# A change to a kernel

A Trainium2 kernel in Tile. Each change is traced through the code before it is run; then its result is given, and at the end why.

## The inputs

From the reference program:

~~~python
D_MODEL = 2048
BATCH = 1
SEQ = 256
DEPTH = 2
A_HEADS = 16
A_KV_HEADS = 2
A_HEAD_DIM = 64
WINDOW = 128
B_HEADS = 8
B_HEAD_DIM = 128
CONV_K = 4
DN_CHUNK = 64
C_WIDTH = D_MODEL
C_GROUPS = 8
C_CHUNK = 128
C_GROUP_DIM = C_WIDTH // C_GROUPS
D_FF = -(-8 * D_MODEL // (3 * 256)) * 256
EPS = 1e-6
A_Q = A_HEADS * A_HEAD_DIM
A_KV = A_KV_HEADS * A_HEAD_DIM
B_W = B_HEADS * B_HEAD_DIM
EVEN_IN = A_Q + 2 * A_KV + 4 * B_W + 2 * B_HEADS
MIX_OUT = A_Q + B_W
EVEN_SPLITS = [int(s) for s in np.cumsum([A_Q, A_KV, A_KV, 3 * B_W, B_W, B_HEADS])]
DEPTH_2 = 1
MIX_W = D_MODEL
ATT_W = MIX_W // 2
HEAD_DIM = 128
N_ATT_HEADS = ATT_W // HEAD_DIM
CONV_W = MIX_W // 4
CONV_TAPS = 3
POOL_W = MIX_W - ATT_W - CONV_W
POOL_WINDOWS = (2, 4, 8, 16)
POOL_GROUP = POOL_W // len(POOL_WINDOWS)
Q_BLOCK = 128
LN_EPS = 1e-5
DEEPNORM_ALPHA = (2 * DEPTH_2) ** 0.25
DEEPNORM_BETA = (8 * DEPTH_2) ** -0.25
IN_W = sum(IN_WIDTHS)
_drawn_inputs = setup_inputs
def setup_inputs(seed=0):
    out = dict(first_inputs(seed))
    for name, value in second_inputs(seed + 1).items():
        if name != "x":
            out[name + "_2"] = value
    return out
def setup_inputs(seed=0):
    import zlib
    import numpy as np
    out = dict(_drawn_inputs(seed))
    spreads = {}
    factors = {'even_dt_bias': 5.907,
     'even_sinks': 2.96,
     'odd_ln_g': 3.348,
     'odd_ln_b': 8.0,
     'b_f_2': 30.072,
     'pool_scale_2': 4.581,
     'ln_b_2': 2.761}
    for name, (base, spread) in spreads.items():
        noise = np.random.default_rng([zlib.crc32(name.encode()), seed]).standard_normal(out[name].shape)
        drawn = base * np.exp(spread * noise) if base else spread * noise
        out[name] = __import__('jax').numpy.asarray(drawn.astype(out[name].dtype))
    for name, factor in factors.items():
        out[name] = (out[name] * factor).astype(out[name].dtype)
    return out
~~~

## The kernel

This version passes the check below. Parts that the changes do not touch are left out, as marked.

~~~python
from contextlib import ExitStack
import numpy as np
import concourse.bass as bass
import concourse.tile as tile
from concourse import mybir
from concourse._compat import with_exitstack
F32 = mybir.dt.float32
F32R = mybir.dt.float32r
AF = mybir.ActivationFunctionType
ALU = mybir.AluOpType
AX = mybir.AxisListType
P = 128
D = 2048
T = 256
NT = 2
KT = D // P
DFF = 5632
EPS = 1e-6
LN_EPS = 1e-5
ALPHA = 2.0 ** 0.25
NEG = -1e30
COLS = {}
# ... lines 23 to 29 left out
NCOLS = _off
ROWS = {"dt": (0, 8), "alog": (8, 8), "sinks": (16, 16), "b_f": (32, 8)}
NROWS = 40
C_IDENT, C_TRIU, C_ONES, C_MKT, C_CAUS, C_PREV = range(6)
POOL_WIN = (2, 4, 8, 16)
@with_exitstack
def kernel_body(
    ctx: ExitStack, tc: tile.TileContext,
    x, cols_d, rows_d, const_d, lvl_d, band_d,
    even_w_in, even_w_out, odd_w_in, odd_w_out, ws_d, ln_g1, ln_b1,
    w_gate, w_up, w_down, fin_row, w_in2, w_out2, pool_w, ln_g2, ln_b2, out, dbg=None,
):
    nc = tc.nc
    const = ctx.enter_context(tc.tile_pool(name="const", bufs=1))
    wrp = ctx.enter_context(tc.tile_pool(name="wrp", bufs=4))
    wsp = ctx.enter_context(tc.tile_pool(name="wsp", bufs=4))
    heap = ctx.enter_context(tc.tile_pool(name="heap", bufs=25))
    tmp = ctx.enter_context(tc.tile_pool(name="tmp", bufs=8))
    small = ctx.enter_context(tc.tile_pool(name="small", bufs=4))
    accp = ctx.enter_context(tc.tile_pool(name="accp", bufs=4, space=bass.MemoryType.PSUM))
    psp = ctx.enter_context(tc.tile_pool(name="psp", bufs=4, space=bass.MemoryType.PSUM))
    def H(name, dt=F32):
        return heap.tile([P, 1024], dt, tag="h", name=name)
    def TMP(name, dt=F32):
        return tmp.tile([P, 512], dt, tag="t", name=name)
    def PS(name):
        return psp.tile([P, 512], F32, tag="ps", name=name)
    def SM(name, w):
        return small.tile([P, w], F32, tag=f"{name}", name=name)
    def v3(ap, a):
        return ap.rearrange("p (a b) -> p a b", a=a)
    def bc_in(ap2, n, m):
        return ap2.unsqueeze(2).to_broadcast([P, n, m])
    def bc_mid(ap2, n, m):
        return ap2.unsqueeze(1).to_broadcast([P, n, m])
    cst = const.tile([P, 6, P], F32, name="cst")
    h = const.tile([P, NT, D], F32, name="h")
    cols = const.tile([P, NCOLS], F32, name="cols")
    rows = const.tile([P, NROWS], F32, name="rows")
    eps6 = const.tile([P, 1], F32, name="eps6")
    eps5 = const.tile([P, 1], F32, name="eps5")
    nc.vector.memset(eps6, EPS)
    nc.vector.memset(eps5, LN_EPS)
    nc.scalar.dma_start(out=cst, in_=const_d)
    xv = x[0].rearrange("(t p) c -> p t c", p=P)
    for nb in range(4):
        nc.sync.dma_start(out=h[:, :, nb * 512:(nb + 1) * 512], in_=xv[:, :, nb * 512:(nb + 1) * 512])
    nc.scalar.dma_start(out=cols, in_=cols_d)
    nc.scalar.dma_start(out=rows, in_=rows_d.partition_broadcast(P))
    ident = cst[:, C_IDENT, :]
    triu = cst[:, C_TRIU, :]
    ones = cst[:, C_ONES, :]
    def col(name, i=0, w=1):
        o = COLS[name][0] + i
        return cols[:, o:o + w]
    def row(name):
        o, w = ROWS[name]
        return rows[:, o:o + w]
    def wchunk(W, row0, nk, n0, nc_):
        raw = wrp.tile([P, 4, 512], F32, tag="raw", name="raw")
        nc.sync.dma_start(
            out=raw[:, :nk, :nc_],
            in_=W[row0:row0 + nk * P, n0:n0 + nc_].rearrange("(k p) n -> p k n", p=P),
        )
        res = []
        for i in range(0, nk, 2):
            n = min(2, nk - i)
            hi = wsp.tile([P, 2, 512], F32R, tag="whi", name="whi")
            lo = wsp.tile([P, 2, 512], F32R, tag="wlo", name="wlo")
            nc.scalar.copy(out=hi[:, :n, :nc_], in_=raw[:, i:i + n, :nc_])
            nc.vector.tensor_tensor(
                out=lo[:, :n, :nc_], in0=raw[:, i:i + n, :nc_],
                in1=hi[:, :n, :nc_].bitcast(F32), op=ALU.subtract,
            )
            for j in range(n):
                res.append((hi[:, j, :nc_], lo[:, j, :nc_]))
        return res
    def mm3(acc, xhi, xlo, whi, wlo, first, last):
        nc.tensor.matmul(acc, lhsT=xhi, rhs=whi, start=first, stop=False)
        nc.tensor.matmul(acc, lhsT=xhi, rhs=wlo, start=False, stop=False)
        nc.tensor.matmul(acc, lhsT=xlo, rhs=whi, start=False, stop=last)
    def linear(xT, W, n0, nc_, rows4, evac):
        acc = [accp.tile([P, 512], F32, tag="acc", name="acc") for _ in range(NT)]
        n4 = len(rows4)
        for c in range(n4):
            ws = wchunk(W, rows4[c], 4, n0, nc_)
            hi_t, lo_t = (v3(a, 4) for a in xT[c])
            for k in range(4):
                for t in range(NT):
                    ts_ = slice(t * P, (t + 1) * P)
                    mm3(acc[t][:, :nc_], hi_t[:, k, ts_], lo_t[:, k, ts_], *ws[k],
                        c == 0 and k == 0, c == n4 - 1 and k == 3)
        for t in range(NT):
            evac(t, acc[t][:, :nc_])
    def linear_small(xT, W, n0, nc_, evac):
        raw = small.tile([P, KT, 16], F32, tag="sraw", name="sraw", bufs=1)
        hi = small.tile([P, KT, 16], F32R, tag="shi", name="shi", bufs=1)
        lo = small.tile([P, KT, 16], F32R, tag="slo", name="slo", bufs=1)
        nc.scalar.dma_start(
            out=raw[:, :, :nc_], in_=W[:, n0:n0 + nc_].rearrange("(k p) n -> p k n", p=P))
        nc.scalar.copy(out=hi[:, :, :nc_], in_=raw[:, :, :nc_])
        nc.vector.tensor_tensor(out=lo[:, :, :nc_], in0=raw[:, :, :nc_],
                                in1=hi[:, :, :nc_].bitcast(F32), op=ALU.subtract)
        for t in range(NT):
            acc = PS("accs")
            for k in range(KT):
                hi_t, lo_t = (v3(a, 4) for a in xT[k // 4])
                ts_ = slice(t * P, (t + 1) * P)
                mm3(acc[:, :nc_], hi_t[:, k % 4, ts_], lo_t[:, k % 4, ts_],
                    hi[:, k, :nc_], lo[:, k, :nc_], k == 0, k == KT - 1)
            evac(t, acc[:, :nc_])
    def tsplit(src, scale, dst):
        hi_t, lo_t = (v3(a, 4) for a in dst)
        for j in range(0, 4, 2):
            ps = PS("pst")
            pv = v3(ps, 2)
            for i in range(2):
                for t in range(NT):
                    nc.tensor.transpose(pv[:, i, t * P:(t + 1) * P], src(j + i, t), ident)
            if scale is None:
                nc.scalar.copy(out=hi_t[:, j:j + 2, :], in_=pv)
                nc.vector.tensor_tensor(out=lo_t[:, j:j + 2, :], in0=pv,
                                        in1=hi_t[:, j:j + 2, :].bitcast(F32), op=ALU.subtract)
            else:
                for i in range(2):
                    s = scale(j + i)
                    nc.scalar.activation(out=hi_t[:, j + i, :], in_=pv[:, i, :], func=AF.Copy, scale=s)
                    nc.vector.scalar_tensor_tensor(
                        out=lo_t[:, j + i, :], in0=pv[:, i, :], scalar=s,
                        in1=hi_t[:, j + i, :].bitcast(F32), op0=ALU.mult, op1=ALU.subtract)
    class Norm:
        def __init__(self, gname):
            self.g = gname
            self.ssq = small.tile([P, NT, 4], F32, tag="ssq", name="ssq")
            self.r = small.tile([P, NT], F32, tag="r", name="r")
            self.xT = []
        def block(self, nb):
            for t in range(NT):
                junk = TMP("junk")
                nc.scalar.activation(out=junk, in_=h[:, t, nb * 512:(nb + 1) * 512], func=AF.Square,
                                     accum_out=self.ssq[:, t, nb:nb + 1])
            dst = (H("xhi", F32R), H("xlo", F32R))
            tsplit(lambda k, t: h[:, t, (nb * 4 + k) * P:(nb * 4 + k + 1) * P],
                   lambda k: col(self.g, nb * 4 + k), dst)
            self.xT.append(dst)
            if nb == 3:
                s = SM("nrm", NT)
                nc.vector.tensor_reduce(out=s, in_=self.ssq, axis=AX.X, op=ALU.add)
                nc.scalar.activation(out=s, in_=s, func=AF.Sqrt, scale=1.0 / D, bias=eps6)
                nc.vector.reciprocal(out=self.r, in_=s)
    def add_h(nb):
        def evac(t, ps):
            hs = h[:, t, nb * 512:(nb + 1) * 512]
            nc.vector.tensor_tensor(out=hs, in0=ps, in1=hs, op=ALU.add)
        return evac
    R16 = [512 * c for c in range(4)]
    def ffn(li, nrm, nxt):
        xT, r = nrm.xT, nrm.r
        hT = {}
        def gate_up(j):
            sg, hid = {}, {}
            def ev_gate(t, ps):
                sg[t] = TMP("sg")
                nc.scalar.activation(out=sg[t], in_=ps, func=AF.Silu, scale=r[:, t:t + 1])
            def ev_up(t, ps):
                hid[t] = TMP("hid")
                nc.vector.scalar_tensor_tensor(out=hid[t], in0=ps, scalar=r[:, t:t + 1],
                                               in1=sg[t], op0=ALU.mult, op1=ALU.mult)
            linear(xT, w_gate[li], j * 512, 512, R16, ev_gate)
            linear(xT, w_up[li], j * 512, 512, R16, ev_up)
            hT[j] = (H("hhi", F32R), H("hlo", F32R))
            tsplit(lambda k, t: hid[t][:, k * P:(k + 1) * P], None, hT[j])
        def down(js, last):
            for nb in range(4):
                linear([hT[j] for j in js], w_down[li], nb * 512, 512, [j * 512 for j in js], add_h(nb))
                if last:
                    nxt.block(nb)
        for j in range(5):
            gate_up(j)
        down([0, 1, 2, 3], False)
        for j in range(5, 9):
            gate_up(j)
        down([4, 5, 6, 7], False)
        for j in range(9, 11):
            gate_up(j)
        down([8, 9, 10], True)
    def even_mixer(nrm, nxt):
        xT, r = nrm.xT, nrm.r
        W = even_w_in[0]
        lvl = H("lvl")
# ... lines 220 to 222 left out
        beta = const.tile([P, 2, 8], F32, name="beta")
        g = const.tile([P, 2, 8], F32, name="g")
        gam = const.tile([P, 2, 8], F32, name="gam")
        egam = const.tile([P, 2, 8], F32, name="egam")
        elast = const.tile([P, 8], F32, name="elast")
        nalog = const.tile([P, 8], F32, name="nalog")
        nc.scalar.activation(out=nalog, in_=row("alog"), func=AF.Exp)
        def ev_ba(t, ps):
            ba = SM("ba", 16)
            nc.scalar.activation(out=ba, in_=ps, func=AF.Copy, scale=r[:, t:t + 1])
            a = SM("araw", 8)
            nc.vector.tensor_tensor(out=a, in0=ba[:, 8:16], in1=row("dt"), op=ALU.add)
            nc.scalar.activation(out=beta[:, t, :], in_=ba[:, 0:8], func=AF.Sigmoid)
            softplus(g[:, t, :], a, 8)
# ... lines 237 to 240 left out
            nc.vector.tensor_copy(out=gam[:, t, :], in_=pg[:, 0:8])
            nc.scalar.activation(out=egam[:, t, :], in_=gam[:, t, :], func=AF.Exp)
            if t == 0:
                nc.tensor.matmul(pg[:, 8:16], lhsT=ones, rhs=g[:, t, :], start=True, stop=True)
                nc.vector.tensor_tensor(out=elast, in0=pg[:, 8:16], in1=gam[:, 0, :], op=ALU.subtract)
                nc.scalar.activation(out=elast, in_=elast, func=AF.Exp)
        linear_small(xT, W, 5376, 16, ev_ba)
        obuf = [H("obuf") for _ in range(2)]
        fo = [SM(f"fo{b}", 8) for b in range(2)]
        def project(n0, w, name):
            res = [TMP(name) for _ in range(NT)]
            def evac(t, ps):
                nc.scalar.activation(out=res[t][:, :w], in_=ps, func=AF.Copy, scale=r[:, t:t + 1])
            linear(xT, W, n0, w, R16, evac)
            return res
        def conv_block(src, c0, dst):
            d3 = v3(dst, 4)
            for j in range(0, 4, 2):
                ps = PS("psc")
                pv = v3(ps, 2)
                for i in range(2):
                    for t in range(NT):
                        nc.tensor.transpose(pv[:, i, t * P:(t + 1) * P],
                                            src[t][:, (j + i) * P:(j + i + 1) * P], ident)
                y = TMP("cy")
                yv = v3(y, 2)
                for i in range(2):
                    w = [col("conv", (c0 + j + i) * 4 + a) for a in range(4)]
                    nc.scalar.activation(out=yv[:, i, :], in_=pv[:, i, :], func=AF.Copy, scale=w[3])
                    for s in (1, 2, 3):
                        nc.vector.scalar_tensor_tensor(
                            out=yv[:, i, s:], in0=pv[:, i, :T - s], scalar=w[3 - s],
                            in1=yv[:, i, s:], op0=ALU.mult, op1=ALU.add)
                nc.scalar.activation(out=d3[:, j:j + 2, :], in_=yv, func=AF.Silu)
        def sumsq(dT, name):
            sq = H("sq")
            nc.scalar.activation(out=sq, in_=dT, func=AF.Square)
            s3 = v3(sq, 4)
            ps = PS("pss")
            for c in range(2):
                for hh in range(4):
                    nc.tensor.matmul(ps[:, c * 4 + hh:c * 4 + hh + 1], lhsT=s3[:, hh, c * P:(c + 1) * P],
                                     rhs=ones[:, 0:1], start=True, stop=True)
            s = SM(name, 8)
            nc.vector.tensor_scalar(out=s, in0=ps[:, 0:8], scalar1=EPS, scalar2=None, op0=ALU.add)
            return s
        def delta(b, q, k, v):
# ... lines 288 to 306 left out
            E, LT, QK, TT, UU = H("E"), H("LT"), H("QK"), H("TT"), H("UU")
# ... lines 308 to 333 left out
            CT = {}
            def mask_level(c, l):
                ct = TMP("ct")
                nc.vector.tensor_tensor(out=v3(ct, 4), in0=v3(ch(LT, c), 4),
                                        in1=bc_mid(lvl3[:, l, :], 4, P), op=ALU.mult)
                CT[c] = v3(ct, 4)
# ... lines 340 to 376 left out
            VR = H("VR")
# ... lines 378 to 387 left out
            def solve(c, rhs):
                pu = PS("psol")
                u3 = v3(ch(UU, c), 4)
                for hh in range(4):
                    nc.tensor.matmul(pu[:, hh * P:(hh + 1) * P], lhsT=u3[:, hh, :],
                                     rhs=rhs[:, hh * P:(hh + 1) * P], start=True, stop=True)
                ut = TMP("ut")
                nc.vector.tensor_tensor(out=v3(ut, 4), in0=v3(pu, 4),
                                        in1=bc_in(dsc[:, c * 4:c * 4 + 4], 4, P), op=ALU.mult)
                return pu, ut
# ... lines 398 to 404 left out
            S = TMP("S")
# ... lines 406 to 412 left out
            for hh in range(4):
                hp = slice(hh * P, (hh + 1) * P)
                nc.vector.scalar_tensor_tensor(out=rhs1[:, hp], in0=pkS[:, hp], scalar=ng[:, hh:hh + 1],
                                               in1=rhs1[:, hp], op0=ALU.mult, op1=ALU.add)
            tq = TMP("tq")
            nc.vector.tensor_tensor(out=v3(tq, 4), in0=v3(pqS, 4), in1=bc_in(egam[:, 1, hs], 4, P), op=ALU.mult)
            _, u1 = solve(1, rhs1)
            for c, u in ((0, u0), (1, u1)):
# ... lines 421 to 426 left out
                if c == 1:
                    nc.vector.tensor_tensor(out=tq, in0=po, in1=tq, op=ALU.add)
                    src = tq
                nc.vector.tensor_tensor(out=v3(oc, 4), in0=v3(src, 4),
                                        in1=bc_in(rq[:, c * 4:c * 4 + 4], 4, P), op=ALU.mult)
                osq = TMP("osq")
                nc.scalar.activation(out=osq, in_=oc, func=AF.Square)
                nc.vector.tensor_reduce(out=fo[b][:, c * 4:c * 4 + 4], in_=v3(osq, 4), axis=AX.X, op=ALU.add)
            nc.scalar.activation(out=fo[b], in_=fo[b], func=AF.Sqrt, scale=1.0 / P, bias=eps6)
            nc.vector.reciprocal(out=fo[b], in_=fo[b])
        kb0 = project(2304, 512, "pj")
        qb0 = project(1280, 512, "pj")
        vb0 = project(3328, 512, "pj")
        delta(0, qb0, kb0, vb0)
        kb1 = project(2816, 512, "pj")
        qb1 = project(1792, 512, "pj")
        vb1 = project(3840, 512, "pj")
        delta(1, qb1, kb1, vb1)
        kva = [TMP("kva") for _ in range(NT)]
        def ev_kv(t, ps):
            k4 = kva[t][:, 0:256].rearrange("p (a d b) -> p a d b", a=2, d=2)
            src = ps[:, 0:128].rearrange("p (a b) -> p a b", a=2)
            for d in range(2):
                nc.scalar.activation(out=k4[:, :, d, :], in_=src, func=AF.Copy, scale=r[:, t:t + 1])
            nc.scalar.activation(out=kva[t][:, 256:384], in_=ps[:, 128:256], func=AF.Copy, scale=r[:, t:t + 1])
        linear(xT, W, 1024, 256, R16, ev_kv)
        kaT = TMP("kaT")
        pk = PS("pka")
        for a in range(2):
# ... lines 456 to 460 left out
        def attn(b, qa):
# ... lines 462 to 472 left out
            for t in range(NT):
                nk = P * (t + 1)
                per = 512 // nk
                py = psp.tile([P, 512], F32, tag="ps", name="py")
# ... lines 477 to 524 left out
        for b in range(2):
            attn(b, project(512 * b, 512, "pj"))
        zs = H("zs"), H("zs")
        def ev_z(b):
            def evac(t, ps):
                nc.scalar.activation(out=v3(zs[b], 2)[:, t, :], in_=ps, func=AF.Silu, scale=r[:, t:t + 1])
            return evac
        for b in range(2):
            linear(xT, W, 4352 + 512 * b, 512, R16, ev_z(b))
        for b in range(2):
            yb = H("yb")
# ... lines 536 to 540 left out
                    nc.vector.scalar_tensor_tensor(
                        out=y4[:, t, k, :], in0=o4[:, t, k, :], scalar=fo[b][:, t * 4 + k:t * 4 + k + 1],
                        in1=z4[:, t, k, :], op0=ALU.mult, op1=ALU.mult)
            yT[2 + b] = (H("yhi", F32R), H("ylo", F32R))
            tsplit(lambda k, t: y4[:, t, k, :], lambda k: col("onorm"), yT[2 + b])
        for nb in range(4):
            linear([yT[i] for i in range(4)], even_w_out[0], nb * 512, 512, R16, add_h(nb))
            nxt.block(nb)
    def softplus(dst, a, w):
        u = SM("spu", 16)[:, :w]
        v = SM("spv", 16)[:, :w]
        nc.vector.tensor_scalar(out=u, in0=a, scalar1=-1.0, scalar2=None, op0=ALU.mult)
        nc.vector.tensor_tensor(out=v, in0=u, in1=a, op=ALU.min)
        nc.scalar.activation(out=v, in_=v, func=AF.Exp)
        nc.scalar.activation(out=v, in_=v, func=AF.Ln, bias=1.0)
        nc.vector.tensor_scalar(out=u, in0=a, scalar1=0.0, scalar2=None, op0=ALU.max)
        nc.vector.tensor_tensor(out=dst, in0=u, in1=v, op=ALU.add)
    def bcast_row(src, name):
        t = [H(name) for _ in range(2)]
        for i in range(2):
            nc.scalar.dma_start(out=t[i], in_=src[i * 1024:(i + 1) * 1024].partition_broadcast(P))
        return t
    def ln_stats(src, eps, name):
        st = small.tile([P, 4, 6], F32, tag="bst", name="bst")
        for i, s in enumerate(src):
            nc.vector.bn_stats(out=st[:, i, :], in_=s)
        mv = SM(name, 2)
        nc.vector.bn_aggr(out=mv, in_=st)
        nc.scalar.activation(out=mv[:, 1:2], in_=mv[:, 1:2], func=AF.Sqrt, bias=eps)
        nc.vector.reciprocal(out=mv[:, 1:2], in_=mv[:, 1:2])
        return mv
    def odd_mixer(nrm, nxt):
        xT, r = nrm.xT, nrm.r
        W = odd_w_in[0]
# ... lines 575 to 578 left out
        def ev_v(nb):
            def evac(t, ps):
                nc.scalar.activation(out=v3(vv[nb], 2)[:, t, :], in_=ps, func=AF.Gelu, scale=r[:, t:t + 1])
            return evac
        for nb in range(4):
            linear(xT, W, 2048 + nb * 512, 512, R16, ev_v(nb))
        lg, lb = bcast_row(ln_g1, "lg"), bcast_row(ln_b1, "lb")
        for t in range(NT):
            pieces = [v3(vv[nb], 2)[:, t, :] for nb in range(4)]
            mv = ln_stats(pieces, eps6, "mv")
            nmr = SM("nmr", 1)
            nc.vector.scalar_tensor_tensor(out=nmr, in0=mv[:, 0:1], scalar=-1.0, in1=mv[:, 1:2],
                                           op0=ALU.mult, op1=ALU.mult)
            for nb in range(4):
                pc = slice((nb % 2) * 512, (nb % 2) * 512 + 512)
                nc.scalar.activation(out=pieces[nb], in_=pieces[nb], func=AF.Identity,
                                     scale=mv[:, 1:2], bias=nmr)
                nc.vector.tensor_tensor(out=pieces[nb], in0=pieces[nb], in1=lg[nb // 2][:, pc], op=ALU.mult)
                nc.vector.tensor_tensor(out=pieces[nb], in0=pieces[nb], in1=lb[nb // 2][:, pc], op=ALU.add)
        yT = {}
        for nb in range(4):
            u = [None, None]
            y = [None, None]
            def ev_u(t, ps):
                u[t] = TMP("u")
                nc.scalar.activation(out=u[t], in_=ps, func=AF.Gelu, scale=r[:, t:t + 1])
            linear(xT, W, nb * 512, 512, R16, ev_u)
            for t in range(NT):
                pm = PS("pmx")
                for gg in range(2):
                    nc.tensor.matmul(pm[:, gg * 256:(gg + 1) * 256], lhsT=v3(ws, 8)[:, nb * 2 + gg, :],
                                     rhs=v3(vv[nb], 2)[:, t, gg * 256:(gg + 1) * 256], start=True, stop=True)
                y[t] = u[t]
                for gg in range(2):
                    gsl = slice(gg * 256, (gg + 1) * 256)
                    nc.vector.scalar_tensor_tensor(out=y[t][:, gsl], in0=pm[:, gsl],
                                                   scalar=col("b_s", nb * 2 + gg), in1=u[t][:, gsl],
                                                   op0=ALU.add, op1=ALU.mult)
            yT[nb] = (H("yhi", F32R), H("ylo", F32R))
            tsplit(lambda k, t: y[t][:, k * P:(k + 1) * P], None, yT[nb])
        for nb in range(4):
            linear([yT[i] for i in range(4)], odd_w_out[0], nb * 512, 512, R16, add_h(nb))
            nxt.block(nb)
    def second(nrm):
        xT, r = nrm.xT, nrm.r
        W = w_in2[0]
        fr = bcast_row(fin_row, "fr")
        ra = SM("ra", NT)
        nc.vector.tensor_scalar(out=ra, in0=r, scalar1=ALPHA, scalar2=None, op0=ALU.mult)
        for t in range(NT):
            for i in range(2):
                hs = h[:, t, i * 1024:(i + 1) * 1024]
                nc.vector.scalar_tensor_tensor(out=hs, in0=hs, scalar=ra[:, t:t + 1], in1=fr[i],
                                               op0=ALU.mult, op1=ALU.mult)
        lf = const.tile([P, 2, 8], F32, name="lf")
        nlf = const.tile([P, 2, 8], F32, name="nlf")
        cum = const.tile([P, 2, 8], F32, name="cum")
        def ev_fg(t, ps):
            a = SM("fga", 8)
            nc.scalar.activation(out=a, in_=ps, func=AF.Copy, scale=r[:, t:t + 1])
            nc.vector.tensor_tensor(out=a, in0=a, in1=row("b_f"), op=ALU.add)
            nc.vector.tensor_scalar(out=a, in0=a, scalar1=-1.0, scalar2=None, op0=ALU.mult)
            softplus(nlf[:, t, :], a, 8)
            nc.vector.tensor_scalar(out=lf[:, t, :], in0=nlf[:, t, :], scalar1=-1.0, scalar2=None, op0=ALU.mult)
            pc = PS("pc")
            nc.tensor.matmul(pc[:, 0:8], lhsT=triu, rhs=lf[:, t, :], start=True, stop=t == 0)
            if t == 1:
                nc.tensor.matmul(pc[:, 0:8], lhsT=ones, rhs=lf[:, 0, :], start=False, stop=True)
            nc.vector.tensor_copy(out=cum[:, t, :], in_=pc[:, 0:8])
        linear_small(xT, W, 4096, 8, ev_fg)
        def project(n0, w, dst_fn, func=AF.Copy):
            def evac(t, ps):
                nc.scalar.activation(out=dst_fn(t), in_=ps, func=func, scale=r[:, t:t + 1])
            linear(xT, W, n0, w, R16, evac)
        yT = {}
        def attn(b):
            dT = []
            for n0, scale in ((0, HD_SCALE), (1024, 1.0)):
                tok = [TMP("qk2") for _ in range(NT)]
                project(n0 + 512 * b, 512, lambda t: tok[t])
                dst = H("qkT2")
                d3 = v3(dst, 4)
                for j in range(0, 4, 2):
                    ps = PS("psq2")
                    pv = v3(ps, 2)
                    for i in range(2):
                        for t in range(NT):
                            nc.tensor.transpose(pv[:, i, t * P:(t + 1) * P],
                                                tok[t][:, (j + i) * P:(j + i + 1) * P], ident)
                    if n0 == 0:
                        nc.scalar.activation(out=d3[:, j:j + 2, :], in_=pv, func=AF.Copy, scale=scale)
                    else:
                        nc.scalar.copy(out=d3[:, j:j + 2, :], in_=pv)
                dT.append(d3)
            q3, k3 = dT
            vt = H("vt2")
            project(2048 + 512 * b, 512, lambda t: v3(vt, 2)[:, t, :])
            v4 = vt.rearrange("p (t a c) -> p t a c", t=2, a=4)
            ya = H("ya2")
            y3 = v3(ya, 2)
            for t in range(NT):
                py = psp.tile([P, 512], F32, tag="ps", name="py2")
                den = SM("den2", 4)
                nk = P * (t + 1)
                for hp in range(0, 4, 2):
                    ps, pc = PS("psa2"), PS("pcb")
                    sc, cb = v3(ps, 2), v3(pc, 2)
                    for i in range(2):
                        hh = hp + i
# ... lines 688 to 705 left out
                    nc.vector.tensor_tensor(out=b3[:, :, :nk], in0=sc[:, :, :nk], in1=b3[:, :, :nk], op=ALU.add)
                    mx = SM("mx2", 2)
                    nc.vector.tensor_reduce(out=mx, in_=b3[:, :, :nk], axis=AX.X, op=ALU.max)
                    nc.vector.tensor_tensor(out=b3[:, :, :nk], in0=b3[:, :, :nk], in1=bc_in(mx, 2, nk),
                                            op=ALU.subtract)
                    nc.scalar.activation(out=b3[:, :, :nk], in_=b3[:, :, :nk], func=AF.Exp)
                    nc.vector.tensor_reduce(out=den[:, hp:hp + 2], in_=b3[:, :, :nk], axis=AX.X, op=ALU.add)
                    pp = PS("ppt2")
                    for i in range(2):
                        for kb in range(t + 1):
                            nc.tensor.transpose(pp[:, (i * 2 + kb) * P:(i * 2 + kb + 1) * P],
                                                b3[:, i, kb * P:(kb + 1) * P], ident)
                    pT = TMP("pT2")
                    nc.scalar.copy(out=v3(pT, 2)[:, :, :nk], in_=v3(pp, 2)[:, :, :nk])
                    for i in range(2):
                        for kb in range(t + 1):
                            j = i * 2 + kb
                            nc.tensor.matmul(py[:, (hp + i) * P:(hp + i + 1) * P], lhsT=pT[:, j * P:(j + 1) * P],
                                             rhs=v4[:, kb, hp + i, :], start=kb == 0, stop=kb == t)
                nc.vector.reciprocal(out=den, in_=den)
                nc.vector.tensor_tensor(out=v3(y3[:, t, :], 4), in0=v3(py, 4), in1=bc_in(den, 4, P), op=ALU.mult)
            return ya
        ya = [attn(b) for b in range(2)]
        u = H("cu")
        gt = H("cg")
        u3, g3 = v3(u, 2), v3(gt, 2)
        project(4616, 512, lambda t: u3[:, t, :])
        def ev_ch(t, ps):
            nc.vector.scalar_tensor_tensor(out=u3[:, t, :], in0=ps, scalar=r[:, t:t + 1], in1=u3[:, t, :],
                                           op0=ALU.mult, op1=ALU.mult)
        linear(xT, W, 5128, 512, R16, ev_ch)
        project(5640, 512, lambda t: g3[:, t, :], AF.Silu)
        def ev_cb(t, ps):
            nc.vector.scalar_tensor_tensor(out=g3[:, t, :], in0=ps, scalar=r[:, t:t + 1], in1=g3[:, t, :],
                                           op0=ALU.mult, op1=ALU.mult)
        linear(xT, W, 4104, 512, R16, ev_cb)
        yT[2] = (H("yhi", F32R), H("ylo", F32R))
        hi_t, lo_t = (v3(a, 4) for a in yT[2])
        for j in range(0, 4, 2):
            pu, pg = PS("pu2"), PS("pg2")
            for src, ps in ((u3, pu), (g3, pg)):
                for i in range(2):
                    for t in range(NT):
                        nc.tensor.transpose(ps[:, i * T + t * P:i * T + (t + 1) * P],
                                            src[:, t, (j + i) * P:(j + i + 1) * P], ident)
            y = TMP("cy2")
            yv, pv = v3(y, 2), v3(pu, 2)
            for i in range(2):
# ... lines 754 to 771 left out
        pg3 = v3(pgt, 2)
        project(6664, 512, lambda t: pg3[:, t, :], AF.Silu)
        pz = H("pz")
        pz3 = v3(pz, 4)
# ... lines 776 to 788 left out
                nc.tensor.matmul(ps[:, gg * P:(gg + 1) * P], lhsT=pz3[:, gg, t * P:(t + 1) * P],
                                 rhs=pw[:, gg * P:(gg + 1) * P], start=True, stop=True)
            nc.vector.tensor_tensor(out=pg3[:, t, :], in0=ps, in1=pg3[:, t, :], op=ALU.mult)
        yT[3] = (H("yhi", F32R), H("ylo", F32R))
        tsplit(lambda k, t: pg3[:, t, k * P:(k + 1) * P], lambda k: col("pscale", k), yT[3])
        for b in range(2):
            ga = [TMP("ga") for _ in range(NT)]
            project(3072 + 512 * b, 512, lambda t: ga[t], AF.Silu)
            yb3 = v3(ya[b], 2)
            for t in range(NT):
                nc.vector.tensor_tensor(out=ga[t], in0=yb3[:, t, :], in1=ga[t], op=ALU.mult)
            yT[b] = (H("yhi", F32R), H("ylo", F32R))
            tsplit(lambda k, t: ga[t][:, k * P:(k + 1) * P], None, yT[b])
        lg, lb = bcast_row(ln_g2, "lg"), bcast_row(ln_b2, "lb")
        st = [small.tile([P, 4, 6], F32, tag="bst", name="bst") for _ in range(NT)]
        order = [2, 3, 0, 1]
        def ev_last(nb):
            ev = add_h(nb)
            def evac(t, ps):
                ev(t, ps)
                nc.vector.bn_stats(out=st[t][:, nb, :], in_=h[:, t, nb * 512:(nb + 1) * 512])
            return evac
        for nb in range(4):
            linear([yT[i] for i in order], w_out2[0], nb * 512, 512, [512 * i for i in order], ev_last(nb))
        ov = out[0].rearrange("(t p) c -> p t c", p=P)
        for t in range(NT):
            mv = SM("mv", 2)
            nc.vector.bn_aggr(out=mv, in_=st[t])
            nc.scalar.activation(out=mv[:, 1:2], in_=mv[:, 1:2], func=AF.Sqrt, bias=eps5)
            nc.vector.reciprocal(out=mv[:, 1:2], in_=mv[:, 1:2])
            nmr = SM("nmr", 1)
            nc.vector.scalar_tensor_tensor(out=nmr, in0=mv[:, 0:1], scalar=-1.0, in1=mv[:, 1:2],
                                           op0=ALU.mult, op1=ALU.mult)
            for nb in range(4):
                pc = slice((nb % 2) * 512, (nb % 2) * 512 + 512)
                hs = h[:, t, nb * 512:(nb + 1) * 512]
                nc.scalar.activation(out=hs, in_=hs, func=AF.Identity, scale=mv[:, 1:2], bias=nmr)
                nc.vector.tensor_tensor(out=hs, in0=hs, in1=lg[nb // 2][:, pc], op=ALU.mult)
                nc.vector.tensor_tensor(out=hs, in0=hs, in1=lb[nb // 2][:, pc], op=ALU.add)
                nc.sync.dma_start(out=ov[:, t, nb * 512:(nb + 1) * 512], in_=hs)
    HD_SCALE = 128.0 ** -0.5
    n_even, n_f0, n_odd, n_f1, n_fin = (None,) * 5
    n_even = Norm("g_even")
    for nb in range(4):
        n_even.block(nb)
    n_f0 = Norm("g_ffn0")
    even_mixer(n_even, n_f0)
    if dbg is not None and "h1" in dbg:
        nc.sync.dma_start(out=dbg["h1"], in_=h)
        return
    n_odd = Norm("g_odd")
    ffn(0, n_f0, n_odd)
    n_f1 = Norm("g_ffn1")
    odd_mixer(n_odd, n_f1)
    n_fin = Norm("g_fin")
    ffn(1, n_f1, n_fin)
    second(n_fin)
def _consts():
    i = np.arange(P)
    c = np.zeros((P, 6, P), np.float32)
    c[:, C_IDENT] = np.eye(P)
    c[:, C_TRIU] = i[:, None] <= i[None, :]
    c[:, C_ONES] = 1.0
    c[:, C_MKT] = np.where(i[None, :] >= i[:, None], 0.0, NEG)
    c[:, C_CAUS] = np.where(i[None, :] <= i[:, None], 0.0, NEG)
    c[:, C_PREV] = np.where(i[None, :] > i[:, None], 0.0, NEG)
    lvl = np.zeros((P, 8, P), np.float32)
    for l in range(7):
        b = i // (1 << l)
        lvl[:, l] = (b[None, :] % 2 == 1) & (b[:, None] == b[None, :] - 1)
    band = np.zeros((2, P, 4, T), np.float32)
    t = np.arange(T)
# ... lines 861 to 868 left out
    def colize(v):
        v = v.reshape(-1, P, *v.shape[1:])
        return np.moveaxis(v, 1, 0).reshape(P, -1)
# ... lines 872 to 892 left out
def kernel(**inputs):
    import concourse.bacc as _bacc
    from concourse.bass_utils import run_bass_kernel_spmd as _run
    nc = _bacc.Bacc("TRN2", target_bir_lowering=False, num_devices=1)
    arrays = {f"in_{k}": np.ascontiguousarray(v) for k, v in _layout(inputs).items()}
    args = [nc.dram_tensor(k, a.shape, mybir.dt.from_np(a.dtype), kind="ExternalInput").ap()
            for k, a in arrays.items()]
    args.append(nc.dram_tensor("out", (1, T, D), F32, kind="ExternalOutput").ap())
    with tile.TileContext(nc) as tc:
        kernel_body(tc, *args)
    r = _run(nc, [arrays], core_ids=[0])
    return r.results[0]["out"]
~~~

## The check

Each version is built for the chip and then run in the instruction-level simulator with its race detector on. The run must end, and the outputs must be finite and agree with the reference within bounds. A version can fail by a data race, a semaphore race, a deadlock, NaN or inf, wrong values, a read of memory that it has not written, or a refusal by the build. The simulator fills memory that was never written with NaN and refuses most reads of bytes that still belong to an earlier tile. Tile gives a tile its slot at its first write; tiles of one tag take their slots in the order in which the code first writes them, while other ready work may be reordered; a deadlock over slots is found when the kernel is built.

## Change 1, to the kernel above

~~~diff
--- before.py
+++ after.py
@@ -37,14 +37,15 @@
     ctx: ExitStack, tc: tile.TileContext,
     x, cols_d, rows_d, const_d, lvl_d, band_d,
     even_w_in, even_w_out, odd_w_in, odd_w_out, ws_d, ln_g1, ln_b1,
-    w_gate, w_up, w_down, fin_row, w_in2, w_out2, pool_w, ln_g2, ln_b2, out, dbg=None,
+    w_gate, w_up, w_down, fin_row, w_in2, w_out2, pool_w, ln_g2, ln_b2, out,
 ):
     nc = tc.nc
     const = ctx.enter_context(tc.tile_pool(name="const", bufs=1))
     wrp = ctx.enter_context(tc.tile_pool(name="wrp", bufs=4))
     wsp = ctx.enter_context(tc.tile_pool(name="wsp", bufs=4))
-    heap = ctx.enter_context(tc.tile_pool(name="heap", bufs=25))
+    heap = ctx.enter_context(tc.tile_pool(name="heap", bufs=27))
     tmp = ctx.enter_context(tc.tile_pool(name="tmp", bufs=8))
+    pjp = ctx.enter_context(tc.tile_pool(name="pjp", bufs=6))
     small = ctx.enter_context(tc.tile_pool(name="small", bufs=4))
     accp = ctx.enter_context(tc.tile_pool(name="accp", bufs=4, space=bass.MemoryType.PSUM))
     psp = ctx.enter_context(tc.tile_pool(name="psp", bufs=4, space=bass.MemoryType.PSUM))
@@ -52,6 +53,8 @@
         return heap.tile([P, 1024], dt, tag="h", name=name)
     def TMP(name, dt=F32):
         return tmp.tile([P, 512], dt, tag="t", name=name)
+    def PJ(name, dt=F32):
+        return pjp.tile([P, 512], dt, tag="pj", name=name)
     def PS(name):
         return psp.tile([P, 512], F32, tag="ps", name=name)
     def SM(name, w):
@@ -63,7 +66,6 @@
     def bc_mid(ap2, n, m):
         return ap2.unsqueeze(1).to_broadcast([P, n, m])
     cst = const.tile([P, 6, P], F32, name="cst")
-    h = const.tile([P, NT, D], F32, name="h")
     cols = const.tile([P, NCOLS], F32, name="cols")
     rows = const.tile([P, NROWS], F32, name="rows")
     eps6 = const.tile([P, 1], F32, name="eps6")
@@ -72,8 +74,14 @@
     nc.vector.memset(eps5, LN_EPS)
     nc.scalar.dma_start(out=cst, in_=const_d)
     xv = x[0].rearrange("(t p) c -> p t c", p=P)
+    hb = [None] * 4
+    def load_x(nb):
+        hb[nb] = H("hb")
+        nc.sync.dma_start(out=v3(hb[nb], 2), in_=xv[:, :, nb * 512:(nb + 1) * 512])
+    def hs(t, nb):
+        return v3(hb[nb], 2)[:, t, :]
     for nb in range(4):
-        nc.sync.dma_start(out=h[:, :, nb * 512:(nb + 1) * 512], in_=xv[:, :, nb * 512:(nb + 1) * 512])
+        load_x(nb)
     nc.scalar.dma_start(out=cols, in_=cols_d)
     nc.scalar.dma_start(out=rows, in_=rows_d.partition_broadcast(P))
     ident = cst[:, C_IDENT, :]
@@ -166,10 +174,10 @@
         def block(self, nb):
             for t in range(NT):
                 junk = TMP("junk")
-                nc.scalar.activation(out=junk, in_=h[:, t, nb * 512:(nb + 1) * 512], func=AF.Square,
+                nc.scalar.activation(out=junk, in_=hs(t, nb), func=AF.Square,
                                      accum_out=self.ssq[:, t, nb:nb + 1])
             dst = (H("xhi", F32R), H("xlo", F32R))
-            tsplit(lambda k, t: h[:, t, (nb * 4 + k) * P:(nb * 4 + k + 1) * P],
+            tsplit(lambda k, t: hs(t, nb)[:, k * P:(k + 1) * P],
                    lambda k: col(self.g, nb * 4 + k), dst)
             self.xT.append(dst)
             if nb == 3:
@@ -179,8 +187,7 @@
                 nc.vector.reciprocal(out=self.r, in_=s)
     def add_h(nb):
         def evac(t, ps):
-            hs = h[:, t, nb * 512:(nb + 1) * 512]
-            nc.vector.tensor_tensor(out=hs, in0=ps, in1=hs, op=ALU.add)
+            nc.vector.tensor_tensor(out=hs(t, nb), in0=ps, in1=hs(t, nb), op=ALU.add)
         return evac
     R16 = [512 * c for c in range(4)]
     def ffn(li, nrm, nxt):
@@ -189,10 +196,10 @@
         def gate_up(j):
             sg, hid = {}, {}
             def ev_gate(t, ps):
-                sg[t] = TMP("sg")
+                sg[t] = PJ("sg")
                 nc.scalar.activation(out=sg[t], in_=ps, func=AF.Silu, scale=r[:, t:t + 1])
             def ev_up(t, ps):
-                hid[t] = TMP("hid")
+                hid[t] = PJ("hid")
                 nc.vector.scalar_tensor_tensor(out=hid[t], in0=ps, scalar=r[:, t:t + 1],
                                                in1=sg[t], op0=ALU.mult, op1=ALU.mult)
             linear(xT, w_gate[li], j * 512, 512, R16, ev_gate)
@@ -244,11 +251,10 @@
                 nc.tensor.matmul(pg[:, 8:16], lhsT=ones, rhs=g[:, t, :], start=True, stop=True)
                 nc.vector.tensor_tensor(out=elast, in0=pg[:, 8:16], in1=gam[:, 0, :], op=ALU.subtract)
                 nc.scalar.activation(out=elast, in_=elast, func=AF.Exp)
-        linear_small(xT, W, 5376, 16, ev_ba)
         obuf = [H("obuf") for _ in range(2)]
         fo = [SM(f"fo{b}", 8) for b in range(2)]
         def project(n0, w, name):
-            res = [TMP(name) for _ in range(NT)]
+            res = [PJ(name) for _ in range(NT)]
             def evac(t, ps):
                 nc.scalar.activation(out=res[t][:, :w], in_=ps, func=AF.Copy, scale=r[:, t:t + 1])
             linear(xT, W, n0, w, R16, evac)
@@ -436,6 +442,7 @@
             nc.vector.reciprocal(out=fo[b], in_=fo[b])
         kb0 = project(2304, 512, "pj")
         qb0 = project(1280, 512, "pj")
+        linear_small(xT, W, 5376, 16, ev_ba)
         vb0 = project(3328, 512, "pj")
         delta(0, qb0, kb0, vb0)
         kb1 = project(2816, 512, "pj")
@@ -544,6 +551,7 @@
             yT[2 + b] = (H("yhi", F32R), H("ylo", F32R))
             tsplit(lambda k, t: y4[:, t, k, :], lambda k: col("onorm"), yT[2 + b])
         for nb in range(4):
+            load_x(nb)
             linear([yT[i] for i in range(4)], even_w_out[0], nb * 512, 512, R16, add_h(nb))
             nxt.block(nb)
     def softplus(dst, a, w):
@@ -600,7 +608,7 @@
             u = [None, None]
             y = [None, None]
             def ev_u(t, ps):
-                u[t] = TMP("u")
+                u[t] = PJ("u")
                 nc.scalar.activation(out=u[t], in_=ps, func=AF.Gelu, scale=r[:, t:t + 1])
             linear(xT, W, nb * 512, 512, R16, ev_u)
             for t in range(NT):
@@ -622,14 +630,16 @@
     def second(nrm):
         xT, r = nrm.xT, nrm.r
         W = w_in2[0]
-        fr = bcast_row(fin_row, "fr")
-        ra = SM("ra", NT)
-        nc.vector.tensor_scalar(out=ra, in0=r, scalar1=ALPHA, scalar2=None, op0=ALU.mult)
-        for t in range(NT):
-            for i in range(2):
-                hs = h[:, t, i * 1024:(i + 1) * 1024]
-                nc.vector.scalar_tensor_tensor(out=hs, in0=hs, scalar=ra[:, t:t + 1], in1=fr[i],
-                                               op0=ALU.mult, op1=ALU.mult)
+        def residual():
+            fr = bcast_row(fin_row, "fr")
+            ra = SM("ra", NT)
+            nc.vector.tensor_scalar(out=ra, in0=r, scalar1=ALPHA, scalar2=None, op0=ALU.mult)
+            for t in range(NT):
+                for nb in range(4):
+                    nc.vector.scalar_tensor_tensor(
+                        out=hs(t, nb), in0=hs(t, nb), scalar=ra[:, t:t + 1],
+                        in1=fr[nb // 2][:, (nb % 2) * 512:(nb % 2) * 512 + 512],
+                        op0=ALU.mult, op1=ALU.mult)
         lf = const.tile([P, 2, 8], F32, name="lf")
         nlf = const.tile([P, 2, 8], F32, name="nlf")
         cum = const.tile([P, 2, 8], F32, name="cum")
@@ -645,7 +655,6 @@
             if t == 1:
                 nc.tensor.matmul(pc[:, 0:8], lhsT=ones, rhs=lf[:, 0, :], start=False, stop=True)
             nc.vector.tensor_copy(out=cum[:, t, :], in_=pc[:, 0:8])
-        linear_small(xT, W, 4096, 8, ev_fg)
         def project(n0, w, dst_fn, func=AF.Copy):
             def evac(t, ps):
                 nc.scalar.activation(out=dst_fn(t), in_=ps, func=func, scale=r[:, t:t + 1])
@@ -654,7 +663,7 @@
         def attn(b):
             dT = []
             for n0, scale in ((0, HD_SCALE), (1024, 1.0)):
-                tok = [TMP("qk2") for _ in range(NT)]
+                tok = [PJ("qk2") for _ in range(NT)]
                 project(n0 + 512 * b, 512, lambda t: tok[t])
                 dst = H("qkT2")
                 d3 = v3(dst, 4)
@@ -670,6 +679,8 @@
                     else:
                         nc.scalar.copy(out=d3[:, j:j + 2, :], in_=pv)
                 dT.append(d3)
+                if b == 0 and n0 == 0:
+                    linear_small(xT, W, 4096, 8, ev_fg)
             q3, k3 = dT
             vt = H("vt2")
             project(2048 + 512 * b, 512, lambda t: v3(vt, 2)[:, t, :])
@@ -726,6 +737,7 @@
                 nc.vector.tensor_tensor(out=v3(y3[:, t, :], 4), in0=v3(py, 4), in1=bc_in(den, 4, P), op=ALU.mult)
             return ya
         ya = [attn(b) for b in range(2)]
+        residual()
         u = H("cu")
         gt = H("cg")
         u3, g3 = v3(u, 2), v3(gt, 2)
@@ -792,7 +804,7 @@
         yT[3] = (H("yhi", F32R), H("ylo", F32R))
         tsplit(lambda k, t: pg3[:, t, k * P:(k + 1) * P], lambda k: col("pscale", k), yT[3])
         for b in range(2):
-            ga = [TMP("ga") for _ in range(NT)]
+            ga = [PJ("ga") for _ in range(NT)]
             project(3072 + 512 * b, 512, lambda t: ga[t], AF.Silu)
             yb3 = v3(ya[b], 2)
             for t in range(NT):
@@ -806,7 +818,7 @@
             ev = add_h(nb)
             def evac(t, ps):
                 ev(t, ps)
-                nc.vector.bn_stats(out=st[t][:, nb, :], in_=h[:, t, nb * 512:(nb + 1) * 512])
+                nc.vector.bn_stats(out=st[t][:, nb, :], in_=hs(t, nb))
             return evac
         for nb in range(4):
             linear([yT[i] for i in order], w_out2[0], nb * 512, 512, [512 * i for i in order], ev_last(nb))
@@ -821,11 +833,11 @@
                                            op0=ALU.mult, op1=ALU.mult)
             for nb in range(4):
                 pc = slice((nb % 2) * 512, (nb % 2) * 512 + 512)
-                hs = h[:, t, nb * 512:(nb + 1) * 512]
-                nc.scalar.activation(out=hs, in_=hs, func=AF.Identity, scale=mv[:, 1:2], bias=nmr)
-                nc.vector.tensor_tensor(out=hs, in0=hs, in1=lg[nb // 2][:, pc], op=ALU.mult)
-                nc.vector.tensor_tensor(out=hs, in0=hs, in1=lb[nb // 2][:, pc], op=ALU.add)
-                nc.sync.dma_start(out=ov[:, t, nb * 512:(nb + 1) * 512], in_=hs)
+                hv = hs(t, nb)
+                nc.scalar.activation(out=hv, in_=hv, func=AF.Identity, scale=mv[:, 1:2], bias=nmr)
+                nc.vector.tensor_tensor(out=hv, in0=hv, in1=lg[nb // 2][:, pc], op=ALU.mult)
+                nc.vector.tensor_tensor(out=hv, in0=hv, in1=lb[nb // 2][:, pc], op=ALU.add)
+                nc.sync.dma_start(out=ov[:, t, nb * 512:(nb + 1) * 512], in_=hv)
     HD_SCALE = 128.0 ** -0.5
     n_even, n_f0, n_odd, n_f1, n_fin = (None,) * 5
     n_even = Norm("g_even")
@@ -833,9 +845,6 @@
         n_even.block(nb)
     n_f0 = Norm("g_ffn0")
     even_mixer(n_even, n_f0)
-    if dbg is not None and "h1" in dbg:
-        nc.sync.dma_start(out=dbg["h1"], in_=h)
-        return
     n_odd = Norm("g_odd")
     ffn(0, n_f0, n_odd)
     n_f1 = Norm("g_ffn1")
~~~

### Trace

1. The diff, hunk by hunk.
- The signature loses `dbg`. `heap` goes from `bufs=25` to `bufs=27`. A new pool `pjp` has `bufs=6`, with helper `PJ` (tag "pj", `[P, 512]` F32).
- Const tile `h` is removed. `hb[nb]` are heap tiles filled by `load_x`, and `hs(t, nb)` gives the view.
- `Norm.block`, `add_h`, the `bn_stats` call and the last loop read `hs(t, nb)` in place of slices of `h`.
- `sg`, `hid`, `res`, `u`, `tok`, `ga` move from tag "t" to tag "pj".
- The even mixer's `linear_small` moves after the second `project`. `load_x(nb)` is added before each output `linear`.
- In `second`, the residual scaling becomes `residual()`, called after both `attn`. Its `linear_small` moves into `attn(0)`.
- The `dbg` exit goes.

2. Who writes `hb` before its first read? `load_x(nb)` runs for nb 0..3 before `n_even.block(0)`. The DMA writes `v3(hb[nb], 2)`, [P, 2, 512], from `xv[:, :, nb*512:...]`. `hs(t, nb)` is `v3(hb[nb], 2)[:, t, :]`. The transposes take `hs(t, nb)[:, k * P:(k + 1) * P]`; for nb=3, k=3 that is columns 384..511, formerly columns 1920..2047 of `h`. Same data, all written.

3. Is the reload right? In the even mixer `load_x(0)` rebinds `hb[0]` to a fresh tile holding x again. Nothing modifies `hb` before that: `n_even.block` only reads it, and the printed mixer lines write other tiles. `add_h(0)` then adds onto the fresh x and `nxt.block(0)` reads that sum. The old tile's last readers are the squares and transposes of `n_even.block(0)`, so its slot comes free early. The values hold for nb 1, 2, 3 likewise.

4. Does a name clash arise with `hs`? In `add_h` the local `hs` assignment is gone, so the closure sees the function. In the last loop the local is now `hv`. The printed delta line `egam[:, 1, hs]` needs a slice; its binding lies in left-out lines of `delta`, where a local assignment would shadow the function without affecting it elsewhere.

5. Moved `linear_small` in the even mixer: `beta`, `g`, `gam`, `egam`, `elast` are written by `ev_ba` after the k and q projections and before `delta(0, ...)`, whose printed lines read `egam`. `project` needs only `r`. Writers still precede readers.

6. Moved `linear_small` in `second`: it runs within `attn(0)` at `n0 == 0`, before the score loop over t. `cum` and the other forget-gate tiles therefore exist before scores that could use them. `PS("accs")` and `PS("pc")` take psp slots between finished `psq2` tiles, so no long-lived psp tile is open there.

7. `residual()`: `hs(t, nb)` is scaled by `ra` and by `fr[nb // 2]` at columns `(nb % 2) * 512`. For nb=3 that is `fr[1][:, 512:1024]`, matching columns 1536..2047. `n_fin.block` has read `hb` earlier, and `ev_last` adds later. All operands are SBUF, and the product is unchanged.

8. Can tag "pj" deadlock with 6 slots? In the even mixer kb0, qb0, vb0 fill all six. The seventh first write is kb1's, after `delta(0)`, whose conv blocks are the readers of those six. In `gate_up`, sg (2) and hid (2) make four. In `second`, `tok` uses two per projection and `ga` two per b. No printed seventh live tile; left-out readers inside `delta` run before kb1.

9. Can tag "h" deadlock with 27 slots? In `ffn`, the end of the last `gate_up` holds xT 8, hb 4, hT[4..7] already used and hT[8..10] 6: 18. Even if the next norm's eight join before xT is released, the count is 26. After five `gate_up` calls it is 8 + 4 + 10 = 22. The odd mixer holds at most xT 8, hb 4, vv 4, ws 1, yT 8 = 25 at the end of its u loop. In `second`, xT 8 + hb 4 + ya 2 + fr 2 + u, gt 2 + yT[2] 2 = 20. `delta` is partly left out, but the first hb set is released there, while two slots were added. No cycle is shown.

10. Does it fit? Per-partition growth is heap +2 × 4096 = 8192, pjp 6 × 2048 = 12288, `h` −16384: net +4096 bytes. The big pools must be added up.
- wrp: 4 × 8192 = 32768.
- wsp: two tags × 4 × 4096 = 32768.
- heap: 27 × 4096 = 110592.
- tmp: 8 × 2048 = 16384.
- pjp: 12288.
- Sum: 204800, exactly 200 KiB.

11. The const pool. `cst` is 3072. `cols`, from printed uses only: five norm gains × 16 = 80, conv 24 × 4 = 96, b_s 8, pscale 4, onorm 1: at least 189 columns, 756 bytes. `rows` 160, eps 8, `beta`, `g`, `gam`, `egam` 256, `elast` and `nalog` 64, `lf`, `nlf`, `cum` 192. At least 4508.

12. The small pool. sraw, shi, slo: 3 × 1024 = 3072 at `bufs=1`. At four buffers each: ssq 128, r 32, nrm 32, ba 256, araw 128, fo0 and fo1 256, spu and spv 512, bst 384, mv 32, nmr 16, ra 32, fga 128, den2 64, mx2 32: 2032. At least 5104, with `sumsq` names and other left-out tags still missing.

13. Total: 204800 + 4508 + 5104 = 214412 bytes at the least. The Trainium skill's SBUF page gives 224 KiB active per partition and about 208 KiB (212992 bytes) usable after the descriptor scratch. The minimum lies 1420 bytes above. The earlier kernel's minimum is 210316, which leaves 2676 bytes for the left-out small tags, so its passing agrees with that limit.

14. Is any pool closed before another opens? Every pool is opened by `ctx.enter_context` on one ExitStack, so all live together to the end, and no space is shared between pools.

15. Weighing: dataflow, names and slot order close on the printed lines. The one fault is space, certain on every schedule and met at the build, resting on the page's approximate limit. The forecast is a refusal for lack of SBUF; the remaining doubt is whether the builder's exact limit is somewhat above 208 KiB.

Verdict before the run: the build refuses it (chance of passing: 27 in 100).

### Result

The version was refused by the build.

~~~text
ValueError: Not enough space for pool "small" with 6.875 kb per partition, max_allocated=0 in MemoryType.SB. There was 3.3125 kb per partition left
  Pool allocated at kernel.py:49
  line 911, in kernel: kernel_body(tc, *args)
~~~

## Trying a fix

Step 13 found this fault. Pool "small" wants 6.875 kb of the 3.3125 kb left, so 3.5625 kb are missing. One 4 kb heap slot covers that; `heap` has the spare slots, while "pj" needs all six and `delta`'s demand on `tmp` is partly left out.

~~~diff
--- before.py
+++ after.py
@@ -44,5 +44,5 @@
     wrp = ctx.enter_context(tc.tile_pool(name="wrp", bufs=4))
     wsp = ctx.enter_context(tc.tile_pool(name="wsp", bufs=4))
-    heap = ctx.enter_context(tc.tile_pool(name="heap", bufs=27))
+    heap = ctx.enter_context(tc.tile_pool(name="heap", bufs=26))
     tmp = ctx.enter_context(tc.tile_pool(name="tmp", bufs=8))
     pjp = ctx.enter_context(tc.tile_pool(name="pjp", bufs=6))
~~~

With 26 slots, 7.3125 kb remain for the 6.875 kb pool, and only PSUM pools follow. The new risk is a slot deadlock in tag "h". The highest printed count is step 9's 26, if the next norm's eight join before xT is released; the odd mixer has at most 25, at `yT[3]`. The even mixer fitted 25 before, and its first `hb` set is free by then. Left-out heap tiles in `odd_mixer` or `second` could exceed the spare slots, but the printed uses leave little room for that. Chance of passing: 88 in 100.

The patched version passed the check.

The run confirms that one `heap` slot covers the shortage and that 26 slots build without deadlock; it was not run on a chip. The patch cures the fault for the check and gives up one of the two added slots. "“pj” needs all six" is too strong: three projections have six tiles open before `delta(0, ...)`, but no run tried fewer. Trimming `pjp` is untested.

## Why change 1 failed

All SBUF pools here stay open together, so their per-partition demands add up, as step 14 found, and the pool named in the refusal is simply the one that no longer fits. What protected `small` before was a margin of 448 bytes: without the change's net growth of 4096, 7488 would have been left for its 7040. The patched version has that same margin again.

On a chip. The build refuses this version, so no program exists and nothing reaches a chip.

The trace in hindsight. Step 13 decided it, with the sums of steps 10 to 12. Its 1420 is a lower bound; the real shortage was 3648. Steps 11 and 12 counted printed tiles only: `small` takes 7040 against the trace's floor of 5104, so 1936 bytes are left-out tags or padding. The doubt in step 15, whether the builder's limit is far enough above 208 KiB, is settled: it is not. The slot findings of steps 8 and 9, which rest partly on left-out `delta` lines, got no test from the first build; the patched version passed with "pj" unchanged and with one heap slot fewer than step 9 assumed.

To carry over. When a change adds a pool or changes the slots or tiles of one, add up the bytes per partition over all live pools and hold the sum against the usable space, because a pool the change never touched can be the one that no longer fits.
